# A change to a kernel

A Trainium2 kernel in raw Bass. Each change is traced through the code before it is run; then its result is given, and at the end why.

## The inputs

From the reference program:

~~~python
D_MODEL = 1024
BATCH = 1
SEQ = 256
DEPTH = 2
POOL_WINDOWS = (2, 4, 8, 16)
POOL_GROUP_DIM = D_MODEL // 8
POOL_WIDTH = POOL_GROUP_DIM * len(POOL_WINDOWS)
ATTN_HEADS = 8
ATTN_HEAD_DIM = 64
ATTN_WIDTH = ATTN_HEADS * ATTN_HEAD_DIM
DILATED_BRANCHES = ((128, 1), (512, 4), (2048, 16))
ATTN_BLOCK = 128
EVEN_IN_WIDTH = POOL_WIDTH + 3 * ATTN_WIDTH
MIX_WIDTH = POOL_WIDTH + ATTN_WIDTH
SSM_EXPAND = 2
SSM_INNER = SSM_EXPAND * D_MODEL
SSM_HEAD_DIM = 64
SSM_HEADS = SSM_INNER // SSM_HEAD_DIM
SSM_GROUPS = 8
SSM_STATE = 128
SSM_CONV = 4
SSM_CHUNK = 128
SSM_CONV_DIM = SSM_INNER + 2 * SSM_GROUPS * SSM_STATE
SSM_IN_WIDTH = SSM_INNER + SSM_CONV_DIM + SSM_HEADS
PEER_HEADS = 8
PEER_N_KEYS = 128
PEER_N_EXPERTS = PEER_N_KEYS * PEER_N_KEYS
PEER_KEY_DIM = 256
PEER_HALF = PEER_KEY_DIM // 2
PEER_TOPK = 16
PEER_TOKEN_BLOCK = 128
PEER_V_SCALE = PEER_HEADS ** -0.5
N_EVEN = (DEPTH + 1) // 2
N_ODD = DEPTH // 2
EPS = 1e-6
~~~

The reference program's inputs, by name, type and shape:

~~~text
x: float32 [1, 256, 1024]
attn_norm: float32 [2, 1024]
ffn_norm: float32 [2, 1024]
even_w_in: float32 [1, 1024, 2048]
pool_w: float32 [1, 4, 128, 128]
pool_scale: float32 [1, 512]
q_gain: float32 [1, 64]
k_gain: float32 [1, 64]
even_w_out: float32 [1, 1024, 1024]
ssm_w_in: float32 [1, 1024, 6176]
conv_w: float32 [1, 4, 4096]
conv_b: float32 [1, 4096]
dt_bias: float32 [1, 32]
a_log: float32 [1, 32]
d_skip: float32 [1, 32]
gate_gain: float32 [1, 2048]
ssm_w_out: float32 [1, 2048, 1024]
peer_w_q: float32 [2, 1024, 2048]
peer_sub_keys: float32 [2, 2, 128, 128]
peer_u: float32 [2, 16384, 1024]
peer_v: float32 [2, 16384, 1024]
~~~

## The kernel

This version passes the check below. Parts that the changes do not touch are left out, as marked.

~~~python
import math
from contextlib import ExitStack
import numpy as np
import concourse.bass as bass
from concourse import mybir
P = 128
D = 1024
KD = D // P
SEQ = 256
NBLK = SEQ // P
DEPTH = 2
POOL_WINDOWS = (2, 4, 8, 16)
NWIN = len(POOL_WINDOWS)
POOL_W = D // 8 * NWIN
HEADS, HD = 8, 64
# ... lines 16 to 18 left out
SH, SP_, SG, SN, TAPS = 32, 64, 8, 128, 4
SI = SH * SP_
DBUF = 3
HPG = SH // SG
GW = HPG * SP_
XBC = SI + 2 * SG * SN
XT = XBC // P
PH, NK, HALF, TOPK = 8, 128, 128, 16
M16 = 2 * PH
WHOLE = TOPK // 2
CAND = WHOLE * TOPK + TOPK - WHOLE
SLOTS = PH * TOPK
CW = 512
CH = KD * CW
NEG = -1.0e30
RING = 8
GROUP = 4
BODY = 2 * RING
STEPS = SLOTS // BODY
# ... lines 38 to 45 stand in the diff
T_END0 = T_OUT0 + 8 + 1
T_IN1 = 5
T_CB = T_IN1 + 32 + 4
T_SCAN = T_CB + 6
T_YT = T_SCAN + 30
# ... lines 51 to 56 stand in the diff
    c = np.zeros((P, C_END), np.float32)
    row, col = np.arange(P)[:, None], np.arange(P)[None, :]
    c[:, C_ID:C_ID + P] = row == col
    c[:, C_TRI:C_TRI + P] = row <= col
    c[:, C_STRI:C_STRI + P] = row > col
    c[:, C_IOTA:] = np.arange(TOPK)
    bands = np.zeros((P, 3, NWIN, P), np.float32)
    for n, w in enumerate(POOL_WINDOWS):
        lag = col - row
        first = ((lag >= 0) & (lag < w)) / np.minimum(col + 1, w) - (lag == 0)
        later = ((lag >= 0) & (lag < w)) / w - (lag == 0)
        before = ((lag + P >= 0) & (lag + P < w)) / w
        for k, band in enumerate((first, later, before)):
            bands[:, k, n] = band
    return c, bands.reshape(P, -1)
def attention_bias():
    dist = np.arange(P)[:, None] + P - np.arange(2 * P)[None, :]
    count = np.zeros((P, 2 * P))
    for window, dilation in BRANCHES:
        count += (dist >= 0) & (dist <= window) & (dist % dilation == 0)
    logs = np.where(count > 0, np.log(np.maximum(count, 1)), NEG)
    slopes = 2.0 ** (-8.0 * np.arange(1, HEADS + 1) / HEADS)
    bias = -slopes[None, :, None] * dist[:, None, :] + logs[:, None, :]
    return np.ascontiguousarray(bias.reshape(P, HEADS * 2 * P).astype(np.float32))
def build_trunk(nc, io):
# ... lines 82 to 84 left out
    AX = mybir.AxisListType.X
    ctx = ExitStack()
    with ctx:
        def sb(name, cols, dt=f32):
# ... lines 89 to 92 left out
        def sem(name):
            if name not in sems:
                sems[name] = ctx.enter_context(nc.semaphore(name))
            return sems[name]
# ... lines 97 to 113 left out
        gate = sb("gate", NBLK * SLOTS)
        stat = sb("stat", 128)
# ... lines 116 to 124 left out
        taps = colc[:, NWIN:NWIN + XT * TAPS].rearrange("p (t j) -> p t j", j=TAPS)
        conv_b = colc[:, NWIN + XT * TAPS:NWIN + XT * TAPS + XT]
# ... lines 127 to 130 left out
        class Carve:
            def __init__(self, start=0, end=SCRATCH):
                self.at, self.end = start, end
            def __call__(self, size, pattern=None, **dims):
                part = scratch[:, self.at:self.at + size]
                self.at += size
                assert self.at <= self.end, self.at
                return part.rearrange(pattern, **dims) if pattern else part
        cut = Carve(end=ROUTING)
# ... lines 140 to 146 left out
        cut = Carve(ROUTING)
# ... lines 148 to 153 left out
        cut = Carve()
        conv_in = cut(2 * 4 * (P + TAPS - 1), "p (n j t) -> p n j t", n=2, j=4)
        xT = cut(2 * CW, "p (n c) -> p n c", n=2)
# ... lines 157 to 161 left out
        dtv = cut(8 * SH, "p (n c) -> p n c", n=8)
        yT = bcT
        cut.at = max(cut.at, ROUTING)
        state = cut(SG * GW, "p (g c) -> p g c", g=SG)
        carry = cut(XT * (TAPS - 1), "p (t c) -> p t c", t=XT)
        y = cut(SI)
        cb = cut(SG * P, "p (g l) -> p g l", g=SG)
        decay = cut(DBUF * CW, "p (n r l) -> p n r l", n=DBUF, r=HPG)
        cut = Carve(end=ROUTING)
        qT = cut(M16 * P, "p (m t) -> p m t", m=M16)
        scores = cut(M16 * NK, "p (m k) -> p m k", m=M16)
        cand = cut(PH * CAND, "p (h c) -> p h c", h=PH)
        onehot = cut(PH // 2 * TOPK * TOPK)
        top_s = cut(M16 * TOPK)
        top_i = cut(M16 * TOPK).bitcast(u32)
        top_if = cut(M16 * TOPK)
        best = cut(SLOTS)
        best_pos = cut(SLOTS).bitcast(u32)
        pos_hi = cut(SLOTS).bitcast(u32)
        pos_lo = cut(SLOTS).bitcast(u32)
        pos_f = cut(3 * SLOTS, "p (i s) -> p i s", i=3)
        picked = cut(2 * SLOTS, "p (i s) -> p i s", i=2)
        expd = cut(SLOTS)
        acc = [bank("acc0"), bank("acc1")]
        act_banks = [bank(f"act_bank{n}") for n in range(3)]
        dve_banks = [bank(f"dve_bank{n}") for n in range(3)]
        def gain_rows(layer, which):
            return io["gains"][layer, which:which + 1].to_broadcast([P, D])
        block = ctx.enter_context(nc.Block())
# ... lines 191 to 201 stand in the diff
                self.seen[name] = self.seen.get(name, 0) + 1
                self.eng.wait_ge(sem(name), self.seen[name])
        class Emptier:
            def __init__(self, eng, kind, banks):
                self.eng, self.kind, self.banks, self.n = eng, kind, banks, 0
            def take(self):
                self.eng.wait_ge(sem(self.kind + "_full"), self.n + 1)
                self.n += 1
                return self.banks[(self.n - 1) % 3]
        class Side:
            def __init__(self, steps):
                self.steps, self.tick = steps, 0
# ... lines 214 to 219 stand in the diff
                self.tick = math.inf
        def head_groups(b):
# ... lines 222 to 228 stand in the diff
            sp.dma_start(gains[:, 0], gain_rows(0, 0)).then_inc(sem("gain_loaded0"), 16)
            sp.dma_start(cst, io["consts"]).then_inc(sem("consts_loaded"), 16)
            def chunk(slot, t, at):
                sp.wait_ge(sem("chunks_free"), t + 1)
                sp.dma_start(wbuf[:, slot].rearrange("p k c -> p (k c)"),
                             io["weights"][at].rearrange("n p c -> p (n c)")).then_inc(sem(f"chunk_in{slot}"), 16)
            def layer_chunks(first, count, back):
                with sp.Fori(first // NWB, (first + count) // NWB) as pair:
                    for slot in range(NWB):
                        chunk(slot, pair * NWB + slot, bass.ds(pair * NWB + (slot - back), 1))
# ... lines 239 to 247 left out
        def _(pool):
            pool.memset(zrow, 0.0).then_inc(sem("zero_row"), 1)
            pool.dma_start(rowc, io["rows"].to_broadcast([P, 2 * HD + 3 * SH])).then_inc(sem("rows_loaded"), 16)
# ... lines 251 to 253 left out
            pool.dma_start(colc, io["cols"]).then_inc(sem("cols_loaded"), 16)
# ... lines 255 to 258 left out
            def gather_step(phase, g):
                layer = phase // NBLK
                for j in range(2):
                    for s in range(RING):
                        pool.wait_ge(sem("slots_free"), g * BODY + (j * RING + s + 1))
                        pool.sem_inc(sem("slot_opened"), 1)
                        if s == 0:
                            pool.tensor_copy(idx_now[:, j * RING:(j + 1) * RING],
                                             idx[:, bass.ds(g * BODY + (j * RING - layer * NBLK * SLOTS), RING)]
                                             ).then_inc(sem("idx_staged"), 1)
                            pool.wait_ge(sem("idx_staged"), g * 2 + (j + 1))
                            pool.sem_inc(sem("slot_opened"), 1)
                        pool.indirect_dma_start(
                            ring[:, s], None, io[f"experts{layer}"],
# ... lines 273 to 281 stand in the diff
            jobs = {"act": 0, "dve": 0}
            chunks = [0]
            def fill(kind):
                n = jobs[kind]
                if n >= 3:
# ... lines 287 to 299 left out
            def row_products(out, lhsT, w, first=True, last=True, cols=CW, tick=None):
                for k in range(KD):
                    ins = pe.matmul(out[:, 0:cols], lhsT[:, k], w[:, k], start=first and k == 0,
                                    stop=last and k == KD - 1)
                    if tick is not None and k % 2 and k < KD - 1:
                        yield tick + k // 2 + 1
# ... lines 306 to 323 left out
            def mixer0(b):
# ... lines 325 to 344 left out
                for n in range(NWIN):
                    cols = slice(n * P, (n + 1) * P)
# ... lines 347 to 398 left out
            def mixer1(b):
# ... lines 400 to 407 left out
                for c in range(8):
                    at = T_IN1 + 4 * c
# ... lines 410 to 447 left out
                def decays(g):
                    out = fill("dve")
                    for r in range(HPG):
                        head = g * HPG + r
# ... lines 452 to 454 left out
                def group_out(g):
                    lane.need("weights_ready")
                    out = fill("dve")
                    for r in range(HPG):
                        head = g * HPG + r
# ... lines 460 to 486 left out
                for n in range(2):
                    for half in range(2):
                        at = T_OUT1 + 4 * (2 * n + half)
# ... lines 490 to 502 left out
            def queries(layer, b, base):
# ... lines 504 to 517 left out
                for c in range(4):
                    at = base + T_Q + 4 * c
# ... lines 520 to 531 left out
            def side(layer, b):
                yield from (mixer1 if layer else mixer0)(b)
                yield from queries(layer, b, T_END1 if layer else T_END0)
# ... lines 535 to 542 left out
            def experts(phase, beside=None):
                if phase:
                    pe.wait_ge(sem("acc_read"), phase)
                b = phase % NBLK
                for n in range(2):
                    pe.matmul(acc[n], zrow[0:1, :], hn[0:1, b, n * CW:(n + 1) * CW], start=True, stop=False,
                              skip_group_check=True)
                first = phase * STEPS
                looped = first + UNROLLED[phase]
                if beside:
                    total = UNROLLED[phase] * BODY
                    for n in range(total + GROUP):
                        if n >= GROUP:
                            sum_slot(first + (n - GROUP) // BODY, (n - GROUP) % BODY)
                        if n < total:
                            beside.upto(pace(phase, n))
                if looped < first + STEPS:
                    with pe.Fori(looped, first + STEPS) as g:
                        for n in range(BODY):
                            sum_slot(g, n)
                for n in range(2):
                    ins = pe.matmul(acc[n], zrow[0:1, :], hn[0:1, b, n * CW:(n + 1) * CW], start=False, stop=True,
                                    skip_group_check=True)
                ins.then_inc(sem("acc_full"), 1)
                if beside:
                    beside.finish()
            pe.sem_inc(sem("chunks_free"), NWB)
# ... lines 570 to 577 stand in the diff
        @block.scalar
        def _(act):
            lane = Lane(act, "act_own")
            banks_in = Emptier(act, "act", act_banks)
            def f(out, in_, func, name=None, **more):
                lane(act.activation(out, in_, func, **more), name)
            def empty(out, func=ACT.Copy, pattern=None, cols=CW, **dims):
                src = banks_in.take()[:, 0:cols]
                f(out, src.rearrange(pattern, **dims) if pattern else src, func, "act_emptied")
            def norm(base):
                yield base + 1
                for n in range(2):
                    empty(hnT[:, 4 * n:4 * n + 4], pattern="p (k t) -> p k t", k=4)
            def mixer0(b):
                yield from norm(0)
# ... lines 593 to 600 left out
                def exp_scores(i):
                    lane.need("scores_biased")
# ... lines 603 to 607 left out
                for i, heads in enumerate(groups):
# ... lines 609 to 616 left out
                    first = NWIN + heads[0] // 2
                    src = banks_in.take()[off:off + HD, 0:n * P].rearrange("p (k t) -> p k t", k=n)
                    f(mixT[off:off + HD, first:first + n], src, ACT.Copy, "act_emptied")
            def mixer1(b):
# ... lines 621 to 633 left out
                for c in range(8):
# ... lines 635 to 643 left out
                    if c == 1:
                        lane.need("sums_ready")
                        f(dtv[:, 5:7].rearrange("p n c -> p (n c)"), dtv[:, 3:5].rearrange("p n c -> p (n c)"), ACT.Exp)
                        lane.tell("decay_factors")
                lane.tell("bc_ready")
                if b + 1 < NBLK:
                    for half in range(4):
                        yield T_CB + 2 + half
                        empty(state[:, 2 * half:2 * half + 2], pattern="p (g c) -> p g c", g=2)
                for g in range(SG):
                    yield T_SCAN + 3 * g + 2
                    lane.need("decay_args")
                    f(decay[:, g % DBUF], decay[:, g % DBUF], ACT.Exp)
                    lane.tell("decay_exp")
                    if g % 2:
# ... lines 659 to 662 left out
                        empty(xT[:, c % 2], ACT.Silu)
                        lane.tell("z_ready")
            def queries(layer, b, base):
                yield base
                yield from norm(base)
                if layer == 0 and b == NBLK - 1:
                    for which in range(2):
                        act.dma_start(gains[:, which], gain_rows(1, which)).then_inc(sem(f"gain_loaded{which}"), 16)
# ... lines 671 to 676 stand in the diff
                    if c >= 1:
# ... lines 678 to 687 stand in the diff
            def take_gelu(g, q):
                cols = slice(q * GROUP, (q + 1) * GROUP)
                act.wait_ge(sem("dot_done"), g * BODY + (q + 1) * GROUP)
                act.activation(acts[:, cols], dots[:, cols], ACT.Gelu).then_inc(sem("gelu_done"), 1)
            def make_diagonals(g, q):
                act.wait_ge(sem("coef_done"), g * 4 + (q + 1))
                act.wait_ge(sem("slots_free"), g * BODY + (q + 1) * GROUP)
# ... lines 695 to 698 left out
            def experts(phase, beside=None):
                first = phase * STEPS
                looped = first + UNROLLED[phase]
                if beside:
                    for n in range(UNROLLED[phase] * BODY):
                        g, q = first + n // BODY, n % BODY // GROUP
                        if n % GROUP == GROUP - 1:
                            take_gelu(g, q)
                        beside.upto(pace(phase, n))
                        if n % GROUP == GROUP - 1:
                            make_diagonals(g, q)
                if looped < first + STEPS:
                    with act.Fori(looped, first + STEPS) as g:
                        for q in range(BODY // GROUP):
                            take_gelu(g, q)
                            make_diagonals(g, q)
                if beside:
                    beside.finish()
            act.dma_start(gains[:, 1], gain_rows(0, 1)).then_inc(sem("gain_loaded1"), 16)
# ... lines 718 to 725 stand in the diff
        @block.vector
        def _(dve):
            lane = Lane(dve, "dve_own")
            banks_in = Emptier(dve, "dve", dve_banks)
            def tt(out, in0, in1, op=ALU.mult, name=None):
                lane(dve.tensor_tensor(out, in0, in1, op), name)
            def ts(out, in0, s1, s2, op0, op1=None, name=None):
                more = () if op1 is None else (op1,)
                lane(dve.tensor_scalar(out, in0, s1, s2, op0, *more), name)
            def stt(out, in0, scalar, in1, op0, op1, name=None):
                lane(dve.scalar_tensor_tensor(out, in0, scalar, in1, op0, op1), name)
            def add_to_stream(b, n, src, name):
                part = h[:, b, n * CW:(n + 1) * CW]
                tt(part, part, src, ALU.add, name)
            def inverse_root(n):
                v, r, t = stat[:, 0:n], stat[:, 32:32 + n], stat[:, 48:48 + n]
                ts(t.bitcast(u32), v.bitcast(u32), 1, None, ALU.logical_shift_right)
                ts(r.bitcast(u32), t.bitcast(u32), -1.0, float(0x5F3759DF), ALU.mult, ALU.add)
                for _ in range(3):
                    stt(t, r, -0.5, r, ALU.mult, ALU.mult)
                    tt(t, t, v)
# ... lines 747 to 757 stand in the diff
                norm(0, 0, b)
                for i in range(2):
                    yield T_IN0 + 4 + 4 * i
                    lane(dve.tensor_copy(qk[:, i], banks_in.take()), "dve_emptied")
                flat = qk.rearrange("p i c -> p (i c)")
                heads = flat.rearrange("p (m e) -> p m e", e=HD)
                tt(qk_sq, flat, flat)
                yield T_IN0 + 9
                lane(dve.reduce_sum(stat[:, 0:16], qk_sq.rearrange("p (m e) -> p m e", e=HD), AX))
                ts(stat[:, 0:16], stat[:, 0:16], 1.0 / HD, EPS, ALU.mult, ALU.add)
                inverse_root(2 * HEADS)
                yield T_IN0 + 10
                tt(heads, heads, stat[:, 32:48].unsqueeze(2).to_broadcast([P, 2 * HEADS, HD]))
                yield T_IN0 + 11
                dve.wait_ge(sem("rows_loaded"), 16)
                for i in range(2):
                    part = qk[:, i].rearrange("p (m e) -> p m e", e=HD)
                    tt(part, part, qk_gain[:, i:i + 1].to_broadcast([P, HEADS, HD]))
                lane.tell("qk_ready")
# ... lines 777 to 779 left out
                def pool_out():
                    dve.wait_ge(sem("cols_loaded"), 16)
                    tt(mixT[:, 0:NWIN], banks_in.take().rearrange("p (n t) -> p n t", n=NWIN),
                       pool_scale.unsqueeze(2).to_broadcast([P, NWIN, P]), name="dve_emptied")
                def bias_scores(i):
# ... lines 785 to 787 left out
                    for j, hd in enumerate(groups[i]):
                        cols = slice(j * keys, (j + 1) * keys)
                        stt(probs[:, i % 2, cols], out[:, cols], HD ** -0.5, bias_t[:, hd, 2 * P - keys:],
                            ALU.mult, ALU.add, "dve_emptied" if hd == groups[i][-1] else None)
                    part = probs[:, i % 2].rearrange("p (j k) -> p j k", k=keys)
# ... lines 793 to 799 left out
                for i, group in enumerate(groups):
# ... lines 801 to 810 left out
                    total = stat[:, 68:68 + n]
                    part = probs[:, i % 2].rearrange("p (j k) -> p j k", k=keys)
# ... lines 813 to 822 left out
            def mixer1(b):
                norm(1, 0, b)
                yield T_IN1 - 1
                tt(dtv[:, 0], banks_in.take()[:, 0:SH], dt_bias, ALU.add, "dve_emptied")
                stt(dtv[:, 2], dtv[:, 0], -1.0, dtv[:, 0], ALU.mult, ALU.max)
                lane.tell("dt_abs")
                yield T_IN1
                lane.need("dt_log")
                stt(dtv[:, 0], dtv[:, 0], 0.0, dtv[:, 6], ALU.max, ALU.add)
                stt(dtv[:, 1], dtv[:, 0], -1.0, eA, ALU.mult, ALU.mult)
                lane.tell("da_ready")
                for c in range(8):
                    yield T_IN1 + 4 * c + 5
                    if c >= 2:
                        lane.need("conv_rows")
                    lane.need("conv_loaded")
                    tiles = conv_in[:, c % 2]
                    tails = carry[:, 4 * c:4 * c + 4]
                    if b:
                        lane(dve.tensor_copy(tiles[:, :, 0:TAPS - 1], tails))
                    else:
                        lane(dve.memset(tiles[:, :, 0:TAPS - 1], 0.0))
                        lane(dve.tensor_copy(tails, tiles[:, :, P:]))
                    if c == 1:
# ... lines 847 to 859 stand in the diff
                step = dtv[:, 0].unsqueeze(2).to_broadcast([P, SH, SP_])
                yield T_CB - 2
                tt(xdt.rearrange(by_head, h=SH), x_rows.rearrange(by_head, h=SH), step)
                yield T_CB - 1
                lane.need("decay_factors")
                if b + 1 < NBLK:
                    tt(y.rearrange(by_head, h=SH), xdt.rearrange(by_head, h=SH),
                       dtv[:, 6].unsqueeze(2).to_broadcast([P, SH, SP_]))
                    lane.tell("xdtw_ready")
                for half in range(2):
                    yield T_CB + 1 + half
                    tt(cb[:, 4 * half:4 * half + 4], banks_in.take().rearrange("p (g l) -> p g l", g=4),
                       tri.unsqueeze(1).to_broadcast([P, 4, P]), name="dve_emptied")
                yield T_CB + 5
                if b + 1 < NBLK:
                    lane.need("xdtw_taken")
                tt(y.rearrange(by_head, h=SH), x_rows.rearrange(by_head, h=SH),
                   d_skip.unsqueeze(2).to_broadcast([P, SH, SP_]))
                def decay_args(g):
# ... lines 879 to 886 stand in the diff
                    part = y[:, g * GW:(g + 1) * GW]
                    if b:
                        tt(y_tmp.rearrange(by_head, h=HPG), out[:, GW:2 * GW].rearrange(by_head, h=HPG),
                           dtv[:, 5, g * HPG:(g + 1) * HPG].unsqueeze(2).to_broadcast([P, HPG, SP_]))
                        tt(part, part, y_tmp, ALU.add)
                    tt(part, part, out[:, 0:GW], ALU.add, "dve_emptied")
                def gate_and_square(c):
                    lane.need("z_ready")
                    part, square = y[:, c * CW:(c + 1) * CW], x_rows[:, c * CW:(c + 1) * CW]
                    tt(part, part, xT[:, c % 2])
                    lane.tell("z_used")
                    tt(square, part, part)
                    lane(dve.reduce_sum(stat[:, 2 * c:2 * c + 2], square.rearrange("p (g c) -> p g c", g=2), AX))
                for g in range(SG + 1):
# ... lines 901 to 907 left out
                    if g < SG:
                        lane.need("decay_exp")
                        tt(decay[:, g % DBUF], decay[:, g % DBUF], cb[:, g:g + 1].to_broadcast([P, HPG, P]))
                        lane.tell("weights_ready")
# ... lines 912 to 914 left out
                ts(stat[:, 0:SG], stat[:, 0:SG], 1.0 / GW, EPS, ALU.mult, ALU.add)
                inverse_root(SG)
                grouped = y.rearrange("p (g c) -> p g c", g=SG)
                for half in range(2):
                    yield T_SCAN + 28 + half
                    part = slice(half * SG // 2, (half + 1) * SG // 2)
                    scale = stat[:, 32:32 + SG][:, part]
                    tt(grouped[:, part], grouped[:, part], scale.unsqueeze(2).to_broadcast([P, SG // 2, GW]))
                lane.tell("y_ready")
                for c in range(4):
                    yield T_YT + 1 + c // 2
                    tt(yT[:, 4 * c:4 * c + 4], banks_in.take().rearrange("p (k t) -> p k t", k=4),
                       gate_gain[:, 4 * c:4 * c + 4].unsqueeze(2).to_broadcast([P, 4, P]), name="dve_emptied")
# ... lines 928 to 953 stand in the diff
                    ts(pos_hi[:, cols], best_pos[:, cols], 4, None, ALU.logical_shift_right)
                    ts(pos_lo[:, cols], best_pos[:, cols], 15, None, ALU.bitwise_and)
                    row, place, beyond = pos_f[:, 0, cols], pos_f[:, 1, cols], pos_f[:, 2, cols]
                    lane(dve.tensor_copy(row, pos_hi[:, cols]))
                    lane(dve.tensor_copy(place, pos_lo[:, cols]))
                    ts(beyond, row, float(WHOLE), None, ALU.is_ge)
                    tt(beyond, beyond, place)
                    tt(row, row, beyond, ALU.add)
                    tt(place, place, beyond, ALU.subtract)
                    both = slice(half * M16 // 2 * TOPK, (half + 1) * M16 // 2 * TOPK)
                    lane(dve.tensor_copy(top_if[:, both], top_i[:, both]))
# ... lines 965 to 1005 stand in the diff
            def dot(phase, g, n):
                slot = n % RING
                dve.wait_ge(sem(f"rows_in{slot}"), g * 32 + 16 * (n // RING + 1))
# ... lines 1009 to 1015 stand in the diff
                at = g * BODY + (q * GROUP - phase // NBLK * NBLK * SLOTS)
                dve.tensor_tensor(coefs[:, cols], acts[:, cols], gate[:, bass.ds(at, GROUP)],
                                  ALU.mult).then_inc(sem("coef_done"), 1)
            def experts(phase, beside=None):
                first = phase * STEPS
                looped = first + UNROLLED[phase]
                if beside:
                    for n in range(UNROLLED[phase] * BODY):
                        g = first + n // BODY
                        dot(phase, g, n % BODY)
                        beside.upto(pace(phase, n))
                        if n % GROUP == GROUP - 1:
                            coefficients(phase, g, n % BODY // GROUP)
                if looped < first + STEPS:
                    with dve.Fori(looped, first + STEPS) as g:
                        for n in range(BODY):
                            dot(phase, g, n)
                            if n % GROUP == GROUP - 1:
                                coefficients(phase, g, n // GROUP)
                if beside:
                    beside.finish()
                dve.wait_ge(sem("acc_full"), phase + 1)
                for n in range(2):
                    add_to_stream(phase % NBLK, n, acc[n], None)
                lane.tell("acc_read")
# ... lines 1041 to 1048 stand in the diff
def chunked(w):
    k, n = w.shape
    w = w.reshape(k // D, KD, P, n // CW, CW)
    return w.transpose(3, 0, 2, 1, 4).reshape(-1, P, CH)
def tiles_last(v):
    return v.reshape(-1, P).T
def kernel(**inputs):
    import concourse.bacc as bacc
    from concourse.bass_utils import run_bass_kernel_spmd
    a = {k: np.asarray(v) for k, v in inputs.items()}
    w_in = a["ssm_w_in"][0]
    even = a["even_w_in"][0]
    pooled, q_and_k, v = np.split(even, [POOL_W, POOL_W + 2 * AW], axis=1)
    consts, bands = shape_constants()
    weights = [chunked(np.concatenate([q_and_k, pooled, v], axis=1)), chunked(a["even_w_out"][0]), chunked(a["peer_w_q"][0]),
               chunked(w_in[:, SI:SI + XBC]), chunked(w_in[:, 0:SI]), chunked(a["ssm_w_out"][0]),
               chunked(a["peer_w_q"][1])]
    conv_w = a["conv_w"][0].reshape(TAPS, XT, P).transpose(2, 1, 0).reshape(P, XT * TAPS)
    arrays = {
        "x": a["x"].reshape(SEQ, D),
        "gains": np.stack([a["attn_norm"], a["ffn_norm"]], axis=1),
        "weights": np.concatenate(weights, axis=0),
        "dt_w": w_in[:, SI + XBC:],
        "rows": np.concatenate([a["q_gain"][0], a["k_gain"][0], a["dt_bias"][0], a["a_log"][0],
                                a["d_skip"][0]])[None, :],
        "cols": np.concatenate([tiles_last(a["pool_scale"][0]), conv_w, tiles_last(a["conv_b"][0]),
                                tiles_last(a["gate_gain"][0])], axis=1),
# ... lines 1076 to 1089 left out
~~~

## The check

Each version is built for the chip and then run in the instruction-level simulator with its race detector on. The run must end, and the outputs must be finite and agree with the reference within bounds. A version can fail by a data race, a semaphore race, a deadlock, NaN or inf, wrong values, a read of memory that it has not written, or a refusal by the build. The simulator fills memory that was never written with NaN and refuses most reads of bytes that still belong to an earlier tile.

## Change 1, to the kernel above

~~~diff
--- before.py
+++ after.py
@@ -38,8 +38,9 @@
 NWB = 2
 L0_CHUNKS = 4 + 2 + 4
 L1_CHUNKS = 8 + 4 + 4 + 4
-UNROLLED = {0: 6, 1: 8, 2: 8, 3: 0}
-SIDE_TICKS = {0: 84, 1: 138, 2: 138}
+UNROLLED = {0: 8, 1: 8, 2: 8, 3: 0}
+PACE = {0: ((0, 128), (0, 124)), 1: ((0, 94, 128), (0, 108, 148)), 2: ((0, 94, 128), (0, 108, 148))}
+T_LEAD = 22
 T_IN0 = 3
 T_ATT = T_IN0 + 16 + 3
 T_OUT0 = T_ATT + 16
@@ -51,6 +52,8 @@
 T_OUT1 = T_YT + 3
 T_END1 = T_OUT1 + 16 + 1
 T_Q = 3
+T_TOP = (T_Q + 9, T_Q + 14, T_Q + 23, T_Q + 28)
+T_FIRST = T_TOP[1] + 8
 C_ID, C_TRI, C_STRI, C_IOTA = 0, P, 2 * P, 3 * P
 C_END = C_IOTA + TOPK
 def shape_constants():
@@ -191,11 +194,15 @@
         class Lane:
             def __init__(self, eng, own):
                 self.eng, self.own, self.count, self.seen = eng, own, {}, {}
-            def __call__(self, instruction, name=None):
+            def start(self, instruction, name=None):
                 name = name or self.own
                 self.count[name] = self.count.get(name, 0) + 1
                 instruction.then_inc(sem(name), 1)
-                self.eng.wait_ge(sem(name), self.count[name])
+                return name, self.count[name]
+            def after(self, started):
+                self.eng.wait_ge(sem(started[0]), started[1])
+            def __call__(self, instruction, name=None):
+                self.after(self.start(instruction, name))
             def tell(self, name):
                 self.eng.sem_inc(sem(name), 1)
             def need(self, name):
@@ -214,6 +221,17 @@
             def upto(self, tick):
                 while self.tick <= tick:
                     self.tick = next(self.steps, math.inf)
+                return self
+            def then(self, steps, lead):
+                def joined():
+                    at = self.tick
+                    yield 0
+                    for tick in self.steps:
+                        yield tick - at
+                    yield lead
+                    for tick in steps:
+                        yield tick + lead
+                return Side(joined())
             def finish(self):
                 for _ in self.steps:
                     pass
@@ -222,7 +240,7 @@
             per = 4 // (b + 1)
             return [list(range(odd + 2 * at, HEADS, 2))[:per] for at in range(0, HEADS // 2, per) for odd in (0, 1)]
         def pace(phase, n):
-            return n * SIDE_TICKS[phase] / (UNROLLED[phase] * BODY)
+            return float(np.interp(n, *PACE[phase]))
         @block.sync
         def _(sp):
             sp.dma_start(h[:, 0], io["x"][0:P]).then_inc(sem("x_loaded0"), 16)
@@ -273,9 +291,11 @@
                             bass.IndirectOffsetOnAxis(idx_now[:, j * RING + s:j * RING + s + 1], 0),
                         ).then_inc(sem(f"rows_in{s}"), 16)
             for phase in range(DEPTH * NBLK):
-                pool.wait_ge(sem("idx_ready"), phase + 1)
-                with pool.Fori(phase * STEPS, (phase + 1) * STEPS) as g:
-                    gather_step(phase, g)
+                for half in range(2):
+                    pool.wait_ge(sem("idx_ready"), 2 * phase + half + 1)
+                    first = phase * STEPS + half * STEPS // 2
+                    with pool.Fori(first, first + STEPS // 2) as g:
+                        gather_step(phase, g)
         @block.tensor
         def _(pe):
             lane = Lane(pe, "pe_own")
@@ -570,8 +590,8 @@
             pe.sem_inc(sem("slots_free"), RING)
             pe.wait_ge(sem("consts_loaded"), 16)
             pe.wait_ge(sem("zero_row"), 1)
-            Side(side(0, 0)).finish()
-            experts(0, Side(side(0, 1)))
+            first = Side(side(0, 0)).upto(T_END0 + T_FIRST)
+            experts(0, first.then(side(0, 1), T_LEAD))
             experts(1, Side(side(1, 0)))
             experts(2, Side(side(1, 1)))
             experts(3)
@@ -671,6 +691,11 @@
                 def scores_in(c):
                     empty(scores[:, 4 * c:4 * c + 4], pattern="p (m k) -> p m k", m=4)
                     lane.tell("scores_ready")
+                def softmax_exp(half):
+                    lane.need("best_ready")
+                    part = expd[:, half * SLOTS // 2:(half + 1) * SLOTS // 2]
+                    f(part, part, ACT.Exp)
+                    lane.tell("best_exp")
                 for c in range(4):
                     yield base + T_Q + 4 * c + 4
                     empty(qT[:, 4 * c:4 * c + 4], pattern="p (m t) -> p m t", m=4)
@@ -678,10 +703,10 @@
                         scores_in(c - 1)
                 yield base + T_Q + 17
                 scores_in(3)
-                yield base + T_Q + 31
-                lane.need("best_ready")
-                f(expd, expd, ACT.Exp)
-                lane.tell("best_exp")
+                yield base + T_FIRST
+                softmax_exp(0)
+                yield base + T_TOP[3] + 8
+                softmax_exp(1)
             def side(layer, b):
                 yield from (mixer1 if layer else mixer0)(b)
                 yield from queries(layer, b, T_END1 if layer else T_END0)
@@ -718,8 +743,8 @@
             act.wait_ge(sem("consts_loaded"), 16)
             act.wait_ge(sem("rows_loaded"), 16)
             f(eA, a_log, ACT.Exp)
-            Side(side(0, 0)).finish()
-            experts(0, Side(side(0, 1)))
+            first = Side(side(0, 0)).upto(T_END0 + T_FIRST)
+            experts(0, first.then(side(0, 1), T_LEAD))
             experts(1, Side(side(1, 0)))
             experts(2, Side(side(1, 1)))
             experts(3)
@@ -747,11 +772,11 @@
                     stt(r, t, 1.5, r, ALU.add, ALU.mult)
             def norm(layer, which, b):
                 dve.wait_ge(sem(f"x_loaded{b}"), 16)
-                dve.wait_ge(sem(f"gain_loaded{which}"), 16 * (layer + 1))
                 lane(dve.tensor_tensor_reduce(out=hn[:, b], in0=h[:, b], in1=h[:, b], scale=1.0, scalar=0.0,
                                               op0=ALU.mult, op1=ALU.add, accum_out=stat[:, 0:1]))
                 ts(stat[:, 0:1], stat[:, 0:1], 1.0 / D, EPS, ALU.mult, ALU.add)
                 inverse_root(1)
+                dve.wait_ge(sem(f"gain_loaded{which}"), 16 * (layer + 1))
                 stt(hn[:, b], h[:, b], stat[:, 32:33], gains[:, which], ALU.mult, ALU.mult)
                 lane.tell("hn_ready")
             def mixer0(b):
@@ -847,13 +872,21 @@
                         lane(dve.tensor_copy(dtv[:, 3:5].rearrange("p n c -> p (n c)"), banks_in.take()[:, 0:2 * SH]),
                              "dve_emptied")
                         lane.tell("sums_ready")
-                    for j in range(4):
-                        t = 4 * c + j
-                        out = xT[:, c % 2, j * P:(j + 1) * P]
-                        ts(out, tiles[:, j, 0:P], taps[:, t, 0:1], conv_b[:, t:t + 1], ALU.mult, ALU.add)
-                        for tap in range(1, TAPS):
-                            stt(out, tiles[:, j, tap:tap + P], taps[:, t, tap:tap + 1], out, ALU.mult, ALU.add)
-                        if j == 1:
+                    for pair in range(2):
+                        for tap in range(TAPS):
+                            for j in (2 * pair, 2 * pair + 1):
+                                t = 4 * c + j
+                                out = xT[:, c % 2, j * P:(j + 1) * P]
+                                if tap == 0:
+                                    done = lane.start(dve.tensor_scalar(
+                                        out, tiles[:, j, 0:P], taps[:, t, 0:1], conv_b[:, t:t + 1], ALU.mult, ALU.add))
+                                else:
+                                    lane.after((done[0], done[1] - 1))
+                                    done = lane.start(dve.scalar_tensor_tensor(
+                                        out, tiles[:, j, tap:tap + P], taps[:, t, tap:tap + 1], out,
+                                        ALU.mult, ALU.add))
+                        lane.after(done)
+                        if pair == 0:
                             yield T_IN1 + 4 * c + 6
                     lane.tell("conv_done")
                 by_head = "p (h e) -> p h e"
@@ -879,8 +912,10 @@
                     out = banks_in.take()
                     for r in range(HPG):
                         head = g * HPG + r
-                        ts(decay[:, g % DBUF, r], out[:, r * P:(r + 1) * P], dtv[:, 3, head:head + 1], 0.0,
-                           ALU.subtract, ALU.min, "dve_emptied" if r == HPG - 1 else None)
+                        done = lane.start(dve.tensor_scalar(
+                            decay[:, g % DBUF, r], out[:, r * P:(r + 1) * P], dtv[:, 3, head:head + 1], 0.0,
+                            ALU.subtract, ALU.min), "dve_emptied" if r == HPG - 1 else None)
+                    lane.after(done)
                     lane.tell("decay_args")
                 def group_out(g):
                     out = banks_in.take()
@@ -928,26 +963,38 @@
                 for n in range(2):
                     yield T_OUT1 + 8 * n + 8
                     add_to_stream(b, n, banks_in.take(), "dve_emptied")
-            def top16(src, values, places):
-                lane(dve.max(values[:, 0:8], src))
-                lane(dve.max_index(places[:, 0:8], values[:, 0:8], src))
-                lane(dve.match_replace(src, values[:, 0:8], src, NEG))
-                lane(dve.max(values[:, 8:16], src))
-                lane(dve.max_index(places[:, 8:16], values[:, 8:16], src))
+            def top16(*rows):
+                steps = [
+                    lambda src, values, places: dve.max(values[:, 0:8], src),
+                    lambda src, values, places: dve.max_index(places[:, 0:8], values[:, 0:8], src),
+                    lambda src, values, places: dve.match_replace(src, values[:, 0:8], src, NEG),
+                    lambda src, values, places: dve.max(values[:, 8:16], src),
+                    lambda src, values, places: dve.max_index(places[:, 8:16], values[:, 8:16], src),
+                ]
+                started = [None] * len(rows)
+                for step in steps:
+                    for n, row in enumerate(rows):
+                        if started[n]:
+                            lane.after(started[n])
+                        started[n] = lane.start(step(*row))
+                lane.after(started[-1])
             def routing(layer, b, base):
                 yield base
                 norm(layer, 1, b)
                 halves = top_s.rearrange("p (h i a) -> p i h a", i=2, a=TOPK)
                 keys = top_if.rearrange("p (h i a) -> p i h a", i=2, a=TOPK)
                 dve.wait_ge(sem("consts_loaded"), 16)
-                def candidates(hd):
-                    first, second = halves[:, 0, hd], halves[:, 1, hd]
-                    grid = cand[:, hd, 0:WHOLE * TOPK].rearrange("p (a b) -> p a b", a=WHOLE)
-                    tt(grid, first[:, 0:WHOLE].unsqueeze(2).to_broadcast([P, WHOLE, TOPK]),
-                       second.unsqueeze(1).to_broadcast([P, WHOLE, TOPK]), ALU.add)
-                    ts(cand[:, hd, WHOLE * TOPK:], first[:, WHOLE:], second[:, 0:1], None, ALU.add)
-                    cols = slice(hd * TOPK, (hd + 1) * TOPK)
-                    top16(cand[:, hd], best[:, cols], best_pos[:, cols])
+                def candidates(heads):
+                    for hd in heads:
+                        first, second = halves[:, 0, hd], halves[:, 1, hd]
+                        grid = cand[:, hd, 0:WHOLE * TOPK].rearrange("p (a b) -> p a b", a=WHOLE)
+                        lane.start(dve.tensor_tensor(grid, first[:, 0:WHOLE].unsqueeze(2).to_broadcast([P, WHOLE, TOPK]),
+                                                     second.unsqueeze(1).to_broadcast([P, WHOLE, TOPK]), ALU.add))
+                        done = lane.start(dve.tensor_scalar(cand[:, hd, WHOLE * TOPK:], first[:, WHOLE:],
+                                                            second[:, 0:1], None, ALU.add))
+                    lane.after(done)
+                    top16(*((cand[:, hd], best[:, hd * TOPK:(hd + 1) * TOPK], best_pos[:, hd * TOPK:(hd + 1) * TOPK])
+                            for hd in heads))
                 def expert_numbers(half, tick):
                     cols = slice(half * SLOTS // 2, (half + 1) * SLOTS // 2)
                     heads = slice(half * PH // 2, (half + 1) * PH // 2)
@@ -965,41 +1012,44 @@
                     hot = onehot.rearrange("p (h s a) -> p h s a", h=PH // 2, s=TOPK)
                     flat = onehot.rearrange("p (n a) -> p n a", a=TOPK)
                     for i in range(2):
-                        yield tick + 1 + i
+                        yield tick + i
                         tt(flat, pos_f[:, i, cols].unsqueeze(2).to_broadcast([P, SLOTS // 2, TOPK]),
                            iota16.unsqueeze(1).to_broadcast([P, SLOTS // 2, TOPK]), ALU.is_equal)
                         tt(hot, hot, keys[:, i, heads].unsqueeze(2).to_broadcast([P, PH // 2, TOPK, TOPK]))
                         lane(dve.reduce_sum(picked[:, i, cols], flat, AX))
                     stt(row, picked[:, 0, cols], float(NK), picked[:, 1, cols], ALU.mult, ALU.add)
                     lane(dve.tensor_copy(idx[:, b * SLOTS + half * SLOTS // 2:b * SLOTS + (half + 1) * SLOTS // 2], row))
+                def softmax(half):
+                    n = PH // 2
+                    cols = slice(half * SLOTS // 2, (half + 1) * SLOTS // 2)
+                    by_head = best[:, cols].rearrange("p (h s) -> p h s", h=n)
+                    exps = expd[:, cols].rearrange("p (h s) -> p h s", h=n)
+                    tt(exps, by_head, by_head[:, :, 0:1].to_broadcast([P, n, TOPK]), ALU.subtract)
+                    lane.tell("best_ready")
+                    yield
+                    lane.need("best_exp")
+                    total = stat[:, 72:72 + n]
+                    lane(dve.reduce_sum(total, exps, AX))
+                    lane(dve.reciprocal(total, total))
+                    at = b * SLOTS + half * SLOTS // 2
+                    tt(gate[:, at:at + SLOTS // 2].rearrange("p (h s) -> p h s", h=n), exps,
+                       total.unsqueeze(2).to_broadcast([P, n, TOPK]))
                 for c in range(4):
-                    at = base + T_Q + 9 + 4 * c + (3 if c >= 2 else 0)
-                    for j in range(4):
-                        if j % 2 == 0:
-                            yield at + j // 2
+                    at = base + T_TOP[c]
+                    for j in range(0, 4, 2):
+                        yield at + j
                         if j == 0:
                             lane.need("scores_ready")
-                        m = 4 * c + j
-                        cols = slice(m * TOPK, (m + 1) * TOPK)
-                        top16(scores[:, m], top_s[:, cols], top_i[:, cols])
-                    for j in range(2):
-                        yield at + 2 + j
-                        candidates(2 * c + j)
+                        pair = range(4 * c + j, 4 * c + j + 2)
+                        top16(*((scores[:, m], top_s[:, m * TOPK:(m + 1) * TOPK], top_i[:, m * TOPK:(m + 1) * TOPK])
+                                for m in pair))
+                    yield at + 4
+                    candidates((2 * c, 2 * c + 1))
                     if c % 2:
-                        yield at + 4
-                        yield from expert_numbers(c // 2, at + 4)
-                lane.tell("idx_ready")
-                by_head = best.rearrange("p (h s) -> p h s", h=PH)
-                exps = expd.rearrange("p (h s) -> p h s", h=PH)
-                tt(exps, by_head, by_head[:, :, 0:1].to_broadcast([P, PH, TOPK]), ALU.subtract)
-                lane.tell("best_ready")
-                yield base + T_Q + 31
-                lane.need("best_exp")
-                total = stat[:, 72:72 + PH]
-                lane(dve.reduce_sum(total, exps, AX))
-                lane(dve.reciprocal(total, total))
-                tt(gate[:, b * SLOTS:(b + 1) * SLOTS].rearrange("p (h s) -> p h s", h=PH), exps,
-                   total.unsqueeze(2).to_broadcast([P, PH, TOPK]))
+                        yield from expert_numbers(c // 2, at + 5)
+                        lane.tell("idx_ready")
+                        for _ in softmax(c // 2):
+                            yield at + 8
             def side(layer, b):
                 yield from (mixer1 if layer else mixer0)(b)
                 yield from routing(layer, b, T_END1 if layer else T_END0)
@@ -1009,7 +1059,6 @@
                 dve.tensor_tensor_reduce(out=ring[:, slot, 0:D], in0=ring[:, slot, 0:D], in1=hn[:, phase % NBLK],
                                          scale=1.0, scalar=0.0, op0=ALU.mult, op1=ALU.add,
                                          accum_out=dots[:, n:n + 1]).then_inc(sem("dot_done"), 1)
-                dve.wait_ge(sem("dot_done"), g * BODY + (n + 1))
             def coefficients(phase, g, q):
                 dve.wait_ge(sem("gelu_done"), g * 4 + (q + 1))
                 cols = slice(q * GROUP, (q + 1) * GROUP)
@@ -1041,8 +1090,8 @@
                 if phase // NBLK == DEPTH - 1:
                     lane.tell("out_ready")
             dve.wait_ge(sem("x_loaded0"), 16)
-            Side(side(0, 0)).finish()
-            experts(0, Side(side(0, 1)))
+            first = Side(side(0, 0)).upto(T_END0 + T_FIRST)
+            experts(0, first.then(side(0, 1), T_LEAD))
             experts(1, Side(side(1, 0)))
             experts(2, Side(side(1, 1)))
             experts(3)
~~~

### Trace

1. The hunks in the diff's order.
- Constants: `UNROLLED[0]` goes from 6 to 8, `PACE` replaces `SIDE_TICKS`, and `T_LEAD`, `T_TOP`, `T_FIRST` are new.
- `Lane`: `start` and `after` split the issue from the wait.
- `Side`: `upto` returns the object, and `then` joins two generators.
- `pace` becomes an interpolation.
- Pool: two `idx_ready` counts per phase, each followed by a half loop.
- PE, ACT, DVE drivers: `upto(T_END0 + T_FIRST)`, then `experts(0, first.then(...))`.
- ACT `queries`: two `softmax_exp` halves on `expd`, using `best_ready` and `best_exp`.
- DVE: `norm` waits for the gain later; the convolution is interleaved on `xT`; `decay_args` waits once; `top16` takes several rows; `candidates` takes two heads; `softmax(half)` writes `gate`; the wait after `dot` is gone.

2. Constants by hand. T_Q = 3, so `T_TOP` = (12, 17, 26, 31) and `T_FIRST` = 17 + 8 = 25. SLOTS = 128, BODY = 16, STEPS = 8. Phase 0 is fully unrolled into n = 0..127, and `pace(0, n)` = n * 124 / 128: 0 at n = 0, about 2.9 at n = 3, 10.66 at n = 11, 11.6 at n = 12.

3. `Lane.start` in the convolution. With prior count k, tap 0 starts j0 (k+1) and j1 (k+2). Tap 1 of j0 waits for `done[1] - 1` = k+1, its own producer, and becomes k+3. Tap 1 of j1 waits for k+2. The last trip waits for k+6 before j1's tap 3, and `lane.after(done)` waits for k+8 at the pair's end. Each accumulating read has its semaphore wait, which matters because the Trainium skill's VectorE page says the DRAIN does not make a read-after-write safe.

4. `top16` with two rows. Row 0 gets counts k+1, k+3, ..., row 1 gets k+2, k+4, .... Each step waits for its row's previous count, so `match_replace` never meets an unfinished `max_index` of its own `src`. The closing wait is on the highest count. In `candidates`, the `lane.after(done)` on the last `tensor_scalar` covers all four writes before the first `dve.max`. Heads 2c and 2c+1 need rows 4c..4c+3 of `top_s`, all produced by the two earlier pairs.

5. Gather halves. For phase 0 the loops are g = 0..3 after `idx_ready` 1 and g = 4..7 after 2; for phase 3 they are g = 24..27 after 7 and 28..31 after 8. The DVE tells twice per routing, eight in all. The second half's `idx` columns are disjoint from those the first loop reads.

6. What does `dot` lose by its missing wait? Consecutive dots use different ring slots and different `dots` columns. Column n is rewritten one g later, after `coefficients` has waited for `gelu_done` of that quarter, and ACT waited for `dot_done` before it. The strict FIFO of VectorE keeps the increments in order. No loss there.

7. Where does the prefix stop on each engine? `while self.tick <= tick` runs the step after a yield whose tick is at most base + 25, with base = T_END0.
DVE: `for _ in softmax(c // 2): yield at + 8` yields 17 + 8 = 25 for c = 1, so the division into `gate` for half 0 is emitted. The next yield is c = 2's `at + 0` = 26. DVE's `first.tick` = base + 26.
ACT: `yield base + T_FIRST` is followed by `softmax_exp(0)`, which is emitted. The next yield is `base + T_TOP[3] + 8` = 39. ACT's `first.tick` = base + 39.
PE: its last lines in `queries` are left out. If its generator is spent, `tick` is inf, but then the loop in `joined` has no trips and `at` is unused.

8. Question: do the engines share an origin after the join? `at = self.tick` takes each engine's own pending tick. ACT's origin is 39, DVE's is 26. ACT's remaining step is thus moved to relative tick 0, while its producer on DVE keeps a later one.

9. ACT in `experts(0)`, n = 0. `n % GROUP` is 0, so there is no `take_gelu`. `beside.upto(0.0)`: the new `Side` has tick 0; `next` yields 0; 0 <= 0, so `next` again resumes `for tick in self.steps`, which advances ACT's generator past its yield of 39. That emits `softmax_exp(1)`: `lane.need("best_ready")`, with `seen` now 2, so a wait for `best_ready` >= 2. The generator ends and `yield lead` gives 22. `take_gelu(0, 0)` comes only at n = 3, behind that wait in ACT's stream.

10. DVE's second `best_ready`. The yields left are 26, 28, 30, 31, 33, 35, then `expert_numbers(1, at + 5)` at 36 and 37. After 37 come the `idx` copy, `idx_ready`, and `softmax(1)` up to `lane.tell("best_ready")`. Relative to 26 that is tick 11, first reached when pace >= 11, at n = 12.
Before that, at n = 3, DVE emits `coefficients(phase, 0, 0)`, whose first line is `dve.wait_ge(sem("gelu_done"), g * 4 + (q + 1))`, that is >= 1.

11. Can anything break the circle? `gelu_done` is raised by `take_gelu` alone in the printed code, and ACT's is behind `best_ready` >= 2. `best_ready` is told once per half by `softmax`; the first tell met `softmax_exp(0)`, and the second follows n = 3, 7 and 11 on DVE. The two engine streams are in order. Hence ACT waits for DVE's n = 12 and DVE waits at n = 3 for ACT. `scores_ready` 3 and 4 are given at ACT ticks 19 and 20, so nothing stops DVE before that point.

12. Remaining places. `norm` still waits for its gain before reading it. `decay_args` issues four writes to separate r slices and waits for the last; with VectorE's FIFO the earlier ones precede it, and this code runs only in layer 1, after phase 0's hold-up. `stat[:, 72:76]` lies inside the former 72:80. `expd` halves are disjoint.

13. Weighing. The circular wait in steps 9 to 11 is certain on every schedule: it is fixed by program order and needs no timing. It is met in phase 0 at the first coefficient quarter, before any layer 1 code. No refusal by the build nor an earlier race appears in the printed lines. The forecast is a hang: ACT on `best_ready` >= 2, DVE on `gelu_done` >= 1, with PE and Pool then stalled behind them.

Verdict before the run: it deadlocks (chance of passing: 4 in 100).

### Result

The version deadlocked.

~~~text
DeadlockException: Deadlock detected!
simulate(): machine quiescent with 53 timeline(s) still parked — deadlock:
  core 0 I-1665: parked on SemWait { wait: SyncWait { sync_type: semaphore, id: 136, ant_name: Some("diag_ready"), wait_mode: sem_ge_imm, wait_value: Some(1), wait_reg: None }, receive_overhead_ns: 29 }
  core 0 I-262: parked on SemWait { wait: SyncWait { sync_type: semaphore, id: 118, ant_name: Some("slots_free"), wait_mode: sem_ge_reg, wait_value: None, wait_reg: Some("Pool_tmp_259") }, receive_overhead_ns: 8 }
[cut]
~~~

## Trying a fix

Steps 8 to 11 found this fault: differing origins in `at = self.tick`. I-1665, likely PE's, awaits `diag_ready` >= 1, which ACT's blocked stream cannot give; I-262 is Pool's register wait on `slots_free`. The message is cut. A common origin with the pending tick kept restores the order.

~~~diff
--- before.py
+++ after.py
@@ -222,9 +222,11 @@
                 while self.tick <= tick:
                     self.tick = next(self.steps, math.inf)
+                self.reached = tick
                 return self
             def then(self, steps, lead):
                 def joined():
-                    at = self.tick
-                    yield 0
+                    at = self.reached
+                    if self.tick < math.inf:
+                        yield self.tick - at
                     for tick in self.steps:
                         yield tick - at
~~~

All origins become base + 25. DVE's second `best_ready` follows tick 12, at n = 13; ACT's `softmax_exp(1)` comes at tick 14, n = 15, after `take_gelu(0, 3)`, whose dot precedes DVE's wait for `best_exp`. A spent PE generator skips its infinite tick. Every remainder ends by 14, before the lead of 22. The main risk is a race that the deadlock hid, in the unwaited dots or the layer 1 convolution; the printed counts look sound. Chance of passing: 83 in 100.

The patched version passed the check.

The pass confirms that the origin kept in `self.reached` ends the hang in the simulator; the patched version was not run on a chip. It cures the fault and keeps the change; pending steps only move later, DVE's to tick 1 and ACT's to 14. The first try's statement that ACT gives `diag_ready` rests on left-out lines, as do its PE case and, for PE, the claim that every remainder ends by 14. In the printed code only the three `experts(0, first.then(...))` calls use `then`.

## Why change 1 failed

The rule, from the code: each engine's stream runs its waits in program order, so a wait emitted ahead of work that its own producer needs before it can signal closes a cycle. At a join, pending ticks on different engines keep their order when one origin is subtracted from all of them; with different origins they may lose it.

Before the change `Side(side(0, 0)).finish()` emitted the whole first side ahead of `experts(0)`, so no pending step crossed a join. A chip would hang too: the Trainium skill's page "Debugging Trainium Hangs" lists an unsatisfiable set of semaphore waits as a cause.

The trace in hindsight. Steps 7 to 11 decided it and hold on recount: the pending ticks of 39 and 26, ACT's early wait, and DVE's wait at n = 3 against its tell at n = 12. Step 7's remark on PE rests on left-out lines and was put as a condition; the cycle does not need it. The waits of ACT and DVE themselves are not in the printed message, but the patched version changes only the join's origin, its first pending step and the guard for a spent generator, and it passes. That pass also ran the interleaved convolution, the `top16` rows, the half gathers and the dropped `dot` wait of steps 3 to 6, together and in the simulator only.

To carry over. When a change rebases per-engine schedules at a join, compute each engine's origin separately and check that every cross-engine wait is still emitted after the interleaved work that its producer's stream needs before it signals. An origin taken from each engine's own next pending step need not agree between engines.
